# A change to a kernel

A Trainium2 kernel in raw Bass. Each change is traced through the code before it is run; then its result is given, and at the end why.

## The inputs

From the reference program:

~~~python
D_MODEL = 1024
BATCH = 1
SEQ = 256
DEPTH = 1
RET_HEADS = 4
RET_QK_DIM = 64
RET_V_DIM = 128
RET_CHUNK = 128
RET_WIDTH = RET_HEADS * RET_V_DIM
MOBA_HEADS = 8
MOBA_HEAD_DIM = 64
MOBA_WIDTH = MOBA_HEADS * MOBA_HEAD_DIM
MOBA_BLOCK = 256
MOBA_TOPK = 3
MOBA_QBLOCK = 64
REL_BUCKETS = 32
REL_MAX_DIST = 128
D_FF = -(-8 * D_MODEL // (3 * 256)) * 256
MIX_WIDTH = RET_WIDTH + MOBA_WIDTH
IN_COLS = 2 * RET_HEADS * RET_QK_DIM + 2 * RET_WIDTH + 3 * MOBA_WIDTH
EPS = 1e-6
ROPE_BASE = 10000.0
kernel_name = "hybrid_retention_moba_sandwich_block"
_drawn_inputs = setup_inputs
def setup_inputs(seed: int = 0) -> dict:
    key = jax.random.key(seed)
    ks = jax.random.split(key, 12)
    f32 = jnp.float32
    def w(k, shape, fan_in):
        return jax.random.normal(k, shape, f32) * fan_in ** -0.5
    def gain(k):
        return 1.0 + 0.02 * jax.random.normal(k, (DEPTH, D_MODEL), f32)
    return {
        "x": jax.random.normal(ks[0], (BATCH, SEQ, D_MODEL), f32),
        "w_in": w(ks[1], (DEPTH, D_MODEL, IN_COLS), D_MODEL),
        "w_out": w(ks[2], (DEPTH, MIX_WIDTH, D_MODEL), MIX_WIDTH),
        "pre_mix_norm": gain(ks[3]),
        "post_mix_norm": gain(ks[4]),
        "pre_ffn_norm": gain(ks[5]),
        "post_ffn_norm": gain(ks[6]),
        "rel_bias": 0.5 * jax.random.normal(ks[7], (REL_BUCKETS, MOBA_HEADS), f32),
        "w_gate": w(ks[8], (DEPTH, D_MODEL, D_FF), D_MODEL),
        "w_up": w(ks[9], (DEPTH, D_MODEL, D_FF), D_MODEL),
        "w_down": w(ks[10], (DEPTH, D_FF, D_MODEL), D_FF),
    }
def setup_inputs(seed=0):
    import zlib
    import numpy as np
    out = dict(_drawn_inputs(seed))
    spreads = {}
    factors = {'post_mix_norm': 3.484, 'pre_ffn_norm': 3.235, 'post_ffn_norm': 4.753}
    for name, (base, spread) in spreads.items():
        noise = np.random.default_rng([zlib.crc32(name.encode()), seed]).standard_normal(out[name].shape)
        drawn = base * np.exp(spread * noise) if base else spread * noise
        out[name] = __import__('jax').numpy.asarray(drawn.astype(out[name].dtype))
    for name, factor in factors.items():
        out[name] = (out[name] * factor).astype(out[name].dtype)
    return out
~~~

## The kernel

This version passes the check below. Parts that the changes do not touch are left out, as marked.

~~~python
import math
from contextlib import ExitStack
import numpy as np
import concourse.bass as bass
from concourse import mybir
F32 = mybir.dt.float32
F32R = mybir.dt.float32r
BF16 = mybir.dt.bfloat16
ALU = mybir.AluOpType
ACT = mybir.ActivationFunctionType
AX_X = mybir.AxisListType.X
P = 128
D = 1024
S = 256
NT = S // P
NK = D // P
RH, RD, RV = 4, 64, 128
MH, MD = 8, 64
MB = MH * MD // P
IN_COLS = 2 * RH * RD + 2 * RH * RV + 3 * MH * MD
DFF = -(-8 * D // (3 * 256)) * 256
EPS = 1e-6
BUCKETS, MAX_DIST = 32, 128
CW = 512
UNIT = 1024
RQK_COL, RV_COL, RG_COL, MQ_COL, MK_COL, MV_COL = range(6)
ORDER = [MQ_COL, MK_COL, MV_COL, RQK_COL, RV_COL, RG_COL]
NG = IN_COLS // CW
UPG = NK * CW // UNIT
KPU = UNIT // CW
N_IN = NG * UPG
# ... lines 32 to 44 stand in the diff
LO_UNITS = {16: [], 17: [21], 18: [22], 19: [23, 24]}
MASKED = 1e30
REV = 2 * P + S // 2
Q_T, K_T, S0, RQK_T = 6, 9, 10, 18
PT_LAG, PV_LAG = 2, 3
RS_SLOT = {19: [0], 20: [1, 2], 21: [3]}
# ... lines 51 to 56 stand in the diff
def hybrid_layer(nc, xt, x, g_post_mix, g_pre_ffn, g_post_ffn, rel_bias,
                 w_in, w_out, w_gu, w_dn, ident_c, rope_c, decay_c, bucket_c, bias_row, out):
    with ExitStack() as ctx:
        def sb(name, shape, dt=F32, scope=ctx):
            return scope.enter_context(nc.sbuf_tensor(name, shape, dt))
        def sem(name):
            return ctx.enter_context(nc.semaphore(name))
        raw = sb("raw", [P, RAW, UNIT])
        w_hi = sb("w_hi", [P, RING, UNIT], F32R)
        w_lo = sb("w_lo", [P, RING, UNIT], F32R)
        a_hi = sb("a_hi", [P, NK, S], F32R)
        a_lo = sb("a_lo", [P, NK, S], F32R)
        m_hi = sb("m_hi", [P, NK, S], F32R)
        m_lo = sb("m_lo", [P, NK, S], F32R)
        xs = sb("xs", [P, NT, D])
        xg = sb("xg", [P, NT, D])
        gm = sb("gm", [P, D])
        gp = sb("gp", [P, D])
# ... lines 75 to 84 stand in the diff
        RET_ = 4
        FACTORS = [(what, t) for what in (X_, RET_, MIX_, X1_, F_) for t in range(NT)]
        with ExitStack() as attn:
            v = sb("v", [P, NT, CW], scope=attn)
            rv = sb("rv", [P, NT, CW], scope=attn)
            decay = sb("decay", [P, RH, 3 * P], scope=attn)
            rope = sb("rope", [P, NT, 3, RD // 2], scope=attn)
# ... lines 92 to 103 left out
            with ExitStack() as late:
# ... lines 105 to 108 left out
                with ExitStack() as mid:
                    bias = sb("bias", [P, MH, S], scope=mid)
                    qT = sb("qT", [P, MB, S], scope=mid)
                    kT = sb("kT", [P, MB, S], scope=mid)
                    pr = sb("pr", [P, 3, 3 * P], scope=mid)
                    pT = sb("pT", [P, 2, 3 * P], scope=mid)
                with ExitStack() as tail:
                    ret = sb("ret", [P, NT, CW], scope=tail)
                    gate = sb("gate", [P, NT, CW], scope=tail)
                    mix = sb("mix", [P, NT, D], scope=tail)
# ... lines 119 to 128 stand in the diff
        bank45 = ctx.enter_context(nc.psum_tensor("bank45", [P, 2, CW], F32))
        bank67 = ctx.enter_context(nc.psum_tensor("bank67", [P, 2, CW], F32))
        pj = [bank01, bank23]
        wk = bank45
        po = bank67
        ro = bank01
        pm = [bank67, bank23]
# ... lines 136 to 141 stand in the diff
        warmed = sem("warmed")
        zeros_ready = sem("zeros_ready")
        hi_half = sem("hi_half")
        lo_half = sem("lo_half")
        hi_ready = sem("hi_ready")
        lo_ready = sem("lo_ready")
        w_used = sem("w_used")
        d_used = sem("d_used")
        xt_loaded = [sem(f"xt_loaded{i}") for i in range(NK // KPU)]
# ... lines 151 to 155 left out
        ident_loaded = sem("ident_loaded")
# ... lines 157 to 206 left out
        mixg_ready = sem("mixg_ready")
        mixn_ready = sem("mixn_ready")
        x1_ready = sem("x1_ready")
        gu_done = sem("gu_done")
        sil_ready = [sem(f"sil_ready{t}") for t in range(NT)]
        hid_ready = [sem(f"hid_ready{t}") for t in range(NT)]
# ... lines 213 to 230 stand in the diff
            return xT[:, NK + k * S:NK + (k + 1) * S]
        def wait_x_block(eng, k):
            if k == 0:
# ... lines 234 to 241 stand in the diff
            if t == 0:
                eng.wait_ge(proj_done, group + 1)
            else:
                eng.wait_ge(w_used, UPG * (group + 1))
        def wait_mixer(eng, t, c):
            if (t, c) == (1, 1):
# ... lines 248 to 270 stand in the diff
            for n in range(N_IN):
                if 5 <= n < 5 + NT:
                    sp.dma_start(xs[:, n - 5, :], x[(n - 5) * P:(n - 4) * P, :]).then_inc(x_loaded[n - 5], 16)
                if n == 6:
                    sp.dma_start(ident[:, :], ident_c).then_inc(ident_loaded, 16)
                if n < HALVED:
                    for i in range(KPU):
                        sp.dma_start(raw[:, n, i * CW:(i + 1) * CW], w_in[n][:, i * CW:(i + 1) * CW]
                                     ).then_inc(raw_half[n] if i == 0 else raw_loaded[n], 16)
                        if n == 0:
                            load_x(i, i + 1, xt_first if i == 0 else xt_loaded[0])
                        elif i == 0:
# ... lines 283 to 291 stand in the diff
                    sp.dma_start(decay[:, :, :], decay_c).then_inc(decay_loaded, 16)
                if n == 16:
                    sp.dma_start(gp[:, :], g_pre_ffn.broadcast_to([P, D])).then_inc(gp_loaded, 16)
                if n == 18:
                    sp.dma_start(gm[:, :], g_post_mix.broadcast_to([P, D])).then_inc(gm_loaded, 16)
# ... lines 297 to 318 stand in the diff
                    sp.dma_start(out[t * P:(t + 1) * P, c * CW:(c + 1) * CW],
                                 res[:, t, c * CW:(c + 1) * CW]).then_inc(out_stored, 16)
            sp.wait_ge(out_stored, 16 * 2 * NT)
        @block.gpsimd
        def _(pool):
            def factor(i):
                what, t = FACTORS[i]
                src = rms4[:, t, :] if what == RET_ else va[:, what, t:t + 1]
                dst = rs4[:, t, :] if what == RET_ else rstd[:, what, t:t + 1]
                pool.wait_ge(var_ready, i + 1)
                pool.tensor_tensor(dst, src, half[:, 0:src.shape[1]], ALU.pow).then_inc(rstd_ready, 1)
            pool.memset(rel[BUCKETS:BUCKETS + 1, :], 1.0).then_inc(rel_one, 1)
# ... lines 331 to 336 stand in the diff
            pool.dma_start(bias_row, brow[:, :]).then_inc(brow_stored, 16)
            for i in range(NT):
                factor(i)
            pool.wait_ge(brow_stored, 16)
            pool.wait_ge(x_lo, NK)
            pool.dma_start(bias[:, :, :], bass.AP(bias_row.tensor, 0, [[1, P], [REV, MH], [1, S]])
# ... lines 343 to 345 left out
            for t in range(NT):
                pool.wait_ge(x_loaded[t], 16)
                pool.tensor_tensor(xg[:, t, :], xs[:, t, :], gp[:, :], ALU.mult).then_inc(xg_ready, 1)
            pool.wait_ge(xg_ready, NT)
            pool.tensor_tensor(gp[:, :], gm[:, :], gp[:, :], ALU.mult).then_inc(xg_ready, 1)
# ... lines 351 to 353 left out
            for t in range(NT):
                for c in range(2):
                    cols = slice(c * CW, (c + 1) * CW)
                    pool.wait_ge(mixn_ready, 2 * t + c + 1)
                    pool.tensor_tensor(xs[:, t, cols], xs[:, t, cols], mix[:, t, cols], ALU.add
                                       ).then_inc(x1_ready, 1)
                factor(FACTORS.index((X1_, t)))
            for t in range(NT):
                factor(FACTORS.index((F_, t)))
        @block.scalar
        def _(act):
            def hi_in(n):
                wait_raw(act, n)
                if n >= RING:
# ... lines 368 to 378 stand in the diff
            for i in range(NK // KPU):
                for k in range(KPU * i, KPU * (i + 1)):
                    if i < HALVED:
                        cols = slice(k % KPU * CW, (k % KPU + 1) * CW)
                        if k % KPU == 0:
                            act.wait_ge(raw_half[i], 16)
                        else:
                            wait_raw(act, i)
                        act.activation(w_hi[:, i, cols], raw[:, i, cols], ACT.Copy
                                       ).then_inc(hi_half if k % KPU == 0 else hi_ready, 1)
                    wait_x_block(act, k)
                    act.activation(a_hi[:, k, :], x_block(k), ACT.Copy, scale=gain(k)).then_inc(x_hi, 1)
# ... lines 391 to 393 left out
            def rows_out(dst, group, scale, done):
                for t in range(NT):
                    wait_projection(act, group, t)
                    act.activation(dst[:, t, :], pj[group % 2][:, t, :], ACT.Copy,
                                   scale=scale(t)).then_inc(done, 1)
            def turned_out(dst, src, turned, done, order=lambda ap: ap):
                for t in range(NT):
                    act.wait_ge(turned, t + 1)
# ... lines 402 to 406 left out
            for u in range(N_IN):
# ... lines 408 to 419 left out
                if u == 0:
                    act.wait_ge(brow_done, 1)
                    act.activation(brow[:, :], wk[0:MH, 0, 0:REV], ACT.Copy).then_inc(brow_ready, 1)
                if u < NT:
                    act.wait_ge(w_used, 1)
# ... lines 425 to 449 left out
            for t in range(NT):
                wait_projection(act, NG - 1, t)
                act.activation(gate[:, t, :], pj[1][:, t, :], ACT.Silu, scale=r_x(t)).then_inc(gate_ready, 1)
# ... lines 453 to 469 left out
            def x1_squares(t):
                for c in range(2):
                    act.wait_ge(x1_ready, 2 * t + c + 1)
                    squares(X1_, t, c, xs[:, t, c * CW:(c + 1) * CW])
            mixer_squares(0, 0)
            mixer_squares(0, 1)
            mixer_squares(1, 0)
# ... lines 477 to 544 stand in the diff
            def small(ins):
                steps[0] += 1
                ins.then_inc(stat, 1)
                dve.wait_ge(stat, steps[0])
            def lo_in(n):
                dve.wait_ge(hi_ready, n + 1)
                dve.tensor_tensor(w_lo[:, n % RING, :], raw[:, n % RAW, :],
                                  w_hi[:, n % RING, :].bitcast(F32), ALU.subtract).then_inc(lo_ready, 1)
# ... lines 553 to 556 left out
            dve.memset(junk[:, 0:CW // 2], 0.0).then_inc(zeros_ready, 1)
            for i in range(NK // KPU):
                for k in range(KPU * i, KPU * (i + 1)):
                    if i < HALVED:
                        cols = slice(k % KPU * CW, (k % KPU + 1) * CW)
                        dve.wait_ge(hi_half if k % KPU == 0 else hi_ready, i + 1)
                        dve.tensor_tensor(w_lo[:, i, cols], raw[:, i, cols], w_hi[:, i, cols].bitcast(F32),
                                          ALU.subtract).then_inc(lo_half if k % KPU == 0 else lo_ready, 1)
                    wait_x_block(dve, k)
                    dve.wait_ge(x_hi, k + 1)
                    dve.scalar_tensor_tensor(out=a_lo[:, k, :], in0=x_block(k), scalar=gain(k),
                                             in1=a_hi[:, k, :].bitcast(F32), op0=ALU.mult,
                                             op1=ALU.subtract).then_inc(x_lo, 1)
# ... lines 570 to 572 left out
            def rotary(t):
                half = RD // 2
                r = rstd[:, X_, t:t + 1]
                src = pj[1][:, t, :].rearrange("p (n d) -> p n d", d=half)
                halves = pj[1][:, t, :].rearrange("p (n a d) -> p n a d", a=2, d=half)
                turned = rot_b[:, :].rearrange("p (n a d) -> p n a d", a=2, d=half)
# ... lines 579 to 589 left out
            def logits(h):
# ... lines 591 to 593 left out
                for t, (a, b) in enumerate([(0, P), (P, 3 * P)]):
                    ins = dve.tensor_tensor_reduce(out=pr[:, h % 3, a:b], in0=wk[:, 0, a:b],
# ... lines 596 to 599 left out
            for u in range(N_IN):
# ... lines 601 to 641 left out
                if u == MIX_T + 1:
# ... lines 643 to 655 left out
                    for t in range(NT):
                        wait_factor(dve, RET_, t)
                        dve.tensor_tensor(ret[:, t, :].rearrange("p (h e) -> p h e", e=RV),
                                          ro[:, t, :].rearrange("p (h e) -> p h e", e=RV),
                                          rs4[:, t, :].unsqueeze(2).broadcast_to([P, RH, RV]),
                                          ALU.mult).then_inc(ret_ready, 1)
# ... lines 662 to 676 left out
            def scaled(t):
                if t == 0:
                    dve.wait_ge(xg_ready, NT + 1)
                for c in range(2):
                    cols = slice(c * CW, (c + 1) * CW)
# ... lines 682 to 693 left out
                for c in range(2):
                    cols = slice(c * CW, (c + 1) * CW)
                    dve.scalar_tensor_tensor(out=xg[:, t, cols], in0=mix[:, t, cols],
                                             scalar=rstd[:, MIX_, t:t + 1], in1=xg[:, t, cols],
                                             op0=ALU.mult, op1=ALU.add).then_inc(hg_ready, 1)
# ... lines 699 to 704 left out
            def residual(t):
                for c in range(2):
                    cols = slice(c * CW, (c + 1) * CW)
                    dve.scalar_tensor_tensor(out=mix[:, t, cols], in0=pm[t][:, c, :],
                                             scalar=rstd[:, MIX_, t:t + 1], in1=gm[:, cols],
                                             op0=ALU.mult, op1=ALU.mult).then_inc(mixn_ready, 1)
# ... lines 711 to 772 stand in the diff
                    cols = slice(c * CW, (c + 1) * CW)
                    if c == 0:
# ... lines 775 to 782 stand in the diff
                    cols = slice(c * CW, (c + 1) * CW)
                    dve.scalar_tensor_tensor(out=res[:, t, cols], in0=res[:, t, cols],
                                             scalar=rstd[:, F_, t:t + 1], in1=xs[:, t, cols],
                                             op0=ALU.mult, op1=ALU.add).then_inc(res_ready, 1)
        @block.tensor
        def _(pe):
            def product(acc, hi, lo, wh, wl, first, last):
                pe.matmul(acc, hi, wh, start=first, stop=False)
                pe.matmul(acc, hi, wl, start=False, stop=False)
                return pe.matmul(acc, lo, wh, start=False, stop=last)
            def tile(t):
                return slice(t * P, (t + 1) * P)
            def turn(dst, src, blocks, done):
                for b in range(blocks):
                    ins = pe.transpose(dst[:, b * P:(b + 1) * P], src[:, b * P:(b + 1) * P], ident[:, :])
                ins.then_inc(done, 1)
# ... lines 799 to 802 left out
            def first_unit(u):
                for i in range(KPU):
                    k, cols = KPU * u + i, slice(i * CW, (i + 1) * CW)
                    pe.wait_ge(hi_half if i == 0 else hi_ready, u + 1)
# ... lines 807 to 810 left out
                    pe.wait_ge(lo_half if i == 0 else lo_ready, u + 1)
# ... lines 812 to 815 left out
                    for t in range(NT):
                        ins = pe.matmul(pj[0][:, t, :], a_lo[:, k, tile(t)], w_hi[:, u, cols],
                                        start=False, stop=(k == NK - 1))
                        if t == 0 and k == NK - 1:
                            ins.then_inc(proj_done, 1)
                ins.then_inc(w_used, 1)
            def head_rows(h):
                return slice(64 * (h % 2), 64 * (h % 2) + 64)
            for u in range(N_IN):
# ... lines 825 to 827 left out
                else:
                    pe.wait_ge(lo_ready, u + 1)
                for t in range(0 if u < HALVED else NT):
# ... lines 831 to 839 left out
                    for i in range(KPU):
# ... lines 841 to 843 left out
                        ins = product(pj[g % 2][:, t, :], a_hi[:, k, tile(t)], a_lo[:, k, tile(t)],
                                      w_hi[:, u % RING, i * CW:(i + 1) * CW],
                                      w_lo[:, u % RING, i * CW:(i + 1) * CW],
                                      first=(k == 0), last=(k == NK - 1))
# ... lines 848 to 867 left out
                if 0 <= u - S0 < MH:
                    h = u - S0
                    rows, b = head_rows(h), h // 2
# ... lines 871 to 884 left out
                if 0 <= u - (S0 + PV_LAG) < MH:
                    h = u - (S0 + PV_LAG)
                    cols = slice(h * MD, (h + 1) * MD)
# ... lines 888 to 898 left out
                for h in RS_SLOT.get(u, []):
                    rows, b = head_rows(h), h // 2
# ... lines 901 to 909 left out
                    pe.matmul(wk[:, RS_BANK[h], 2 * P:3 * P], rT[rows, 2 + b, tile(1)],
                              rT[rows, b, tile(1)], start=True, stop=True).then_inc(rs_done, 1)
                for h in RPV_SLOT.get(u, []):
                    cols = slice(h * RV, (h + 1) * RV)
# ... lines 914 to 925 left out
            def mixer(t, part, c, between=None):
                for i in range(4 * part, 4 * part + 4):
                    k, n = WOUT_K[i], N_IN + i
                    if t == 0:
                        pe.wait_ge(lo_ready, n + 1)
                    ins = product(pm[t][:, c, :], m_hi[:, k, tile(t)], m_lo[:, k, tile(t)],
                                  w_hi[:, n % RING, c * CW:(c + 1) * CW],
                                  w_lo[:, n % RING, c * CW:(c + 1) * CW],
                                  first=(i == 0), last=(i == N_OUT - 1))
                    if t == 1 and c == 1:
                        ins.then_inc(w_used, 1)
# ... lines 937 to 952 left out
            def turn_scaled(t, c):
                pe.wait_ge(hg_ready, 2 * t + c + 1)
                if t == 1:
                    pe.wait_ge(alo_ready, c + 1)
                turn(ph[:, c, :], xg[:, t, c * CW:(c + 1) * CW], 4, hg_turned)
# ... lines 958 to 977 stand in the diff
                    elif s == GU - 1:
# ... lines 979 to 1029 stand in the diff
                   / np.float32(math.log(MAX_DIST / exact)) * np.float32(BUCKETS - exact)).astype(np.int32)
    return np.where(n < exact, n, np.minimum(far, BUCKETS - 1))
def _constants():
    ident = np.eye(P, dtype=np.float32)
    half = RD // 2
    inv = np.float32(10000.0) ** (-np.arange(half, dtype=np.float32) / np.float32(half))
# ... lines 1036 to 1045 left out
    past = n >= 0
    bucket[_bucket(np.maximum(n, 0))[past], np.arange(REV)[past]] = -1.0
    bucket[BUCKETS, ~past] = MASKED
    return {"ident_c": ident, "rope_c": rope, "decay_c": decay, "bucket_c": bucket}
def _laid_out(i):
    def a(name):
# ... lines 1052 to 1059 stand in the diff
        "x": x,
        "g_post_mix": a("post_mix_norm"),
        "g_pre_ffn": a("pre_ffn_norm"),
        "g_post_ffn": a("post_ffn_norm"),
# ... lines 1064 to 1071 stand in the diff
    from concourse.bass_utils import run_bass_kernel_spmd
    arrays = {k: np.ascontiguousarray(v) for k, v in {**_laid_out(inputs), **_constants()}.items()}
    nc = bacc.Bacc("TRN2", target_bir_lowering=False, num_devices=1)
    args = {k: nc.dram_tensor(f"in_{k}", v.shape, mybir.dt.from_np(v.dtype), kind="ExternalInput").ap()
            for k, v in arrays.items()}
    args["bias_row"] = nc.dram_tensor("bias_row", (MH, REV), F32, kind="Internal").ap()
# ... lines 1078 to 1081 left out
~~~

## The check

Each version is built for the chip and then run in the instruction-level simulator with its race detector on. The run must end, and the outputs must be finite and agree with the reference within bounds. A version can fail by a data race, a semaphore race, a deadlock, NaN or inf, wrong values, a read of memory that it has not written, or a refusal by the build. The simulator fills memory that was never written with NaN and refuses most reads of bytes that still belong to an earlier tile. The race detector takes semaphore waits and drains, with what follows from them, as order. Queue order serves between TensorE's matmuls and transposes, except in the row-tile case below; on another engine it does not order a compute instruction's write after an earlier compute instruction's read, whatever the distance. It also counts as data races, when nothing orders them, two engines on one PSUM bank and 32-partition quadrant, reads included; two matmuls from different row tiles of one tiling mode into one bank and quadrant; and two Pool instructions in which different Q7 cores both read or both write the same 16 partitions, the cores being counted from each operand's start partition. A wait on an engine's compute instruction covers its earlier compute instructions. Most reads of SBUF or PSUM bytes last written under another tensor's name are refused, padding included.

## Change 1, to the kernel above

~~~diff
--- before.py
+++ after.py
@@ -32,13 +32,13 @@
 WOUT_K = [4, 5, 6, 7, 0, 1, 2, 3]
 N_OUT = len(WOUT_K)
 FG = 256
-NF = DFF // FG
 GU = NK * 2 * FG // UNIT
-DN = FG * D // (P * UNIT)
-PER = GU + DN
+FIRST = FG // P
+NB = DFF // P
 RAW = 6
 RING = 8
 DRING = 4
+HBUF = 4
 HALVED = 4
 WARM = 10
 LEAD = 5
@@ -51,6 +51,13 @@
 RS_BANK = [0, 0, 1, 0]
 RPV_SLOT = {21: [0, 1], 22: [2, 3]}
 MIX_T = 22
+BASE = N_IN + N_OUT + GU
+FFN = [("gu", 2 * b + i) for b in (FIRST,) for i in range(2)] + [("dn", b) for b in range(FIRST)]
+for _b in range(FIRST + 1, NB):
+    FFN += [("gu", 2 * _b), ("gu", 2 * _b + 1), ("dn", _b - 1)]
+FFN += [("dn", NB - 1)]
+N_ALL = BASE + len(FFN)
+LEAD_FFN = 6
 def backwards(ap):
     *outer, (step, n) = [list(d) for d in ap.ap]
     return bass.AP(ap.tensor, ap.offset + (n - 1) * step, [*outer, [-step, n]])
@@ -75,10 +82,14 @@
         gf = sb("gf", [P, D])
         junk = sb("junk", [P, CW])
         ident = sb("ident", [P, P])
+        ones = sb("ones", [P, P])
+        diag = sb("diag", [P, NT, P])
+        r_row = sb("r_row", [P, S])
         ms = sb("ms", [P, 4, NT, 2])
         va = sb("va", [P, 4, NT])
         rstd = sb("rstd", [P, 4, NT])
         nq = sb("nq", [P, NT])
+        rf = sb("rf", [P, NT])
         half = sb("half", [P, RH])
         warm = sb("warm", [P, RH])
         X_, MIX_, X1_, F_ = range(4)
@@ -119,10 +130,11 @@
         with ExitStack() as ffn:
             d_hi = sb("d_hi", [P, DRING, UNIT], F32R, scope=ffn)
             d_lo = sb("d_lo", [P, DRING, UNIT], F32R, scope=ffn)
-            h_hi = sb("h_hi", [P, NT, DN, P], F32R, scope=ffn)
-            h_lo = sb("h_lo", [P, NT, DN, P], F32R, scope=ffn)
-            sil = sb("sil", [P, NT, FG], scope=ffn)
-            hid = sb("hid", [P, NT, FG], scope=ffn)
+            h_hi = sb("h_hi", [P, HBUF, S], F32R, scope=ffn)
+            h_lo = sb("h_lo", [P, HBUF, S], F32R, scope=ffn)
+            zed = sb("zed", [P, 2, S], scope=ffn)
+            sil = sb("sil", [P, 2, S], scope=ffn)
+            hid = sb("hid", [P, 2, S], scope=ffn)
             res = sb("res", [P, NT, D], scope=ffn)
         bank01 = ctx.enter_context(nc.psum_tensor("bank01", [P, 2, CW], F32))
         bank23 = ctx.enter_context(nc.psum_tensor("bank23", [P, 2, CW], F32))
@@ -136,6 +148,8 @@
         ph = bank45
         pg = bank01
         pt = bank45
+        pb = [bank01, bank45]
+        pr_row = bank67
         pf = [bank67, bank23]
         raw_half = [sem(f"raw_half{i}") for i in range(HALVED)]
         raw_loaded = [sem(f"raw_loaded{i}") for i in range(RAW)]
@@ -213,18 +227,24 @@
         h_turned = [sem(f"h_turned{t}") for t in range(NT)]
         hhi_ready = [sem(f"hhi_ready{t}") for t in range(NT)]
         hlo_ready = [sem(f"hlo_ready{t}") for t in range(NT)]
-        dn_done = sem("dn_done")
+        ones_ready = sem("ones_ready")
+        diag_ready = sem("diag_ready")
+        row_done = sem("row_done")
+        row_ready = sem("row_ready")
+        rf_ready = sem("rf_ready")
+        z_ready = sem("z_ready")
+        s_ready = sem("s_ready")
+        hb_ready = sem("hb_ready")
+        hbhi_ready = sem("hbhi_ready")
+        hblo_ready = sem("hblo_ready")
         f_done = sem("f_done")
         res_part = sem("res_part")
         res_ready = sem("res_ready")
         out_stored = sem("out_stored")
-        def gu_n(g, s):
-            return N_IN + N_OUT + GU + PER * (g - 1) + s
-        def dn_n(g, j):
-            if isinstance(g, int) and g == NF - 1:
-                return N_IN + N_OUT + GU + PER * g + j
-            return N_IN + N_OUT + GU + PER * g + GU + j
-        assert PER == RAW
+        def unit_n(kind, i):
+            return BASE + FFN.index((kind, i))
+        def w_place(kind, i):
+            return N_IN + N_OUT + (GU if kind == "gu" else 0) + i - (2 * FIRST if kind == "gu" else 0)
         def gain(k):
             return xT[:, k:k + 1]
         def x_block(k):
@@ -234,8 +254,8 @@
                 eng.wait_ge(xt_first, 16)
             elif k == 1 or k % KPU == 0:
                 eng.wait_ge(xt_loaded[k // KPU], 16)
-        def wait_raw(eng, n, rounds=0):
-            eng.wait_ge(raw_loaded[n % RAW], 16 * rounds + 16 * (n // RAW + 1))
+        def wait_raw(eng, n):
+            eng.wait_ge(raw_loaded[n % RAW], 16 * (n // RAW + 1))
         def wait_factor(eng, what, t):
             eng.wait_ge(rstd_ready, FACTORS.index((what, t)) + 1)
         def wait_projection(eng, group, t):
@@ -248,23 +268,18 @@
                 eng.wait_ge(w_used, N_IN + N_OUT)
             else:
                 eng.wait_ge(wm_done, 2 * t + c + 1)
-        def wait_gate_up(eng, g, t):
+        def wait_gate_up(eng, t):
             if t == 0:
-                eng.wait_ge(gu_done, g + 1)
+                eng.wait_ge(gu_done, 1)
             else:
-                eng.wait_ge(w_used, GU * g + (N_IN + N_OUT + GU))
-        def wait_down(eng, g, t):
-            if t == 0:
-                eng.wait_ge(dn_done, g + 1)
-            else:
-                eng.wait_ge(d_used, DN * g + DN)
+                eng.wait_ge(w_used, BASE)
         block = ctx.enter_context(nc.Block())
         @block.sync
         def _(sp):
-            def load(n, slot, src):
-                if not (isinstance(n, int) and n < RAW):
+            def load(n, src):
+                if n >= RAW:
                     sp.wait_ge(lo_ready, n - RAW + 1)
-                sp.dma_start(raw[:, slot, :], src).then_inc(raw_loaded[slot], 16)
+                sp.dma_start(raw[:, n % RAW, :], src).then_inc(raw_loaded[n % RAW], 16)
             def load_x(k0, k1, done):
                 a, b = (NK + k0 * S if k0 else 0), NK + k1 * S
                 sp.dma_start(xT[:, a:b], xt[:, a:b]).then_inc(done, 16)
@@ -283,9 +298,9 @@
                             load_x(KPU * n, KPU * (n + 1), xt_loaded[n])
                 elif n < NK // KPU:
                     load_x(KPU * n, KPU * (n + 1), xt_loaded[n])
-                    load(n, n % RAW, w_in[n])
+                    load(n, w_in[n])
                 else:
-                    load(n, n % RAW, w_in[n])
+                    load(n, w_in[n])
                 if n == 12:
                     sp.dma_start(rope[:, :, :, :], rope_c).then_inc(rope_loaded, 16)
                 if n == 15:
@@ -297,22 +312,11 @@
                 if n == 20:
                     sp.dma_start(gf[:, :], g_post_ffn.broadcast_to([P, D])).then_inc(gf_loaded, 16)
             for i in range(N_OUT):
-                load(N_IN + i, (N_IN + i) % RAW, w_out[i])
-            base = N_IN + N_OUT
-            for s in range(GU):
-                load(base + s, (base + s) % RAW, w_gu[s])
-            def group(g, n0):
-                for s in range(GU):
-                    load(gu_n(g, s), (n0 + s) % RAW, w_gu[GU * g + s])
-                for j in range(DN):
-                    load(dn_n(g - 1, j), (n0 + GU + j) % RAW, w_dn[DN * (g - 1) + j])
-            group(1, gu_n(1, 0))
-            group(2, gu_n(2, 0))
-            with sp.Fori(3, NF - 1, 2) as g:
-                group(g, gu_n(3, 0))
-                group(g + 1, gu_n(4, 0))
-            for j in range(DN):
-                load(dn_n(NF - 1, j), dn_n(NF - 1, j) % RAW, w_dn[DN * (NF - 1) + j])
+                load(N_IN + i, w_out[i])
+            for i in range(GU):
+                load(N_IN + N_OUT + i, w_gu[i])
+            for i, (kind, of) in enumerate(FFN):
+                load(BASE + i, w_gu[GU - 2 * FIRST + of] if kind == "gu" else w_dn[of])
             for t in range(NT):
                 for c in range(2):
                     sp.wait_ge(res_ready, 2 * t + c + 1)
@@ -331,6 +335,7 @@
             pool.wait_ge(rel_one, 1)
             pool.memset(half[:, :], -0.5).then_inc(half_ready, 1)
             pool.wait_ge(half_ready, 1)
+            pool.memset(ones[:, :], 1.0).then_inc(ones_ready, 1)
             pool.dma_start(rel[0:BUCKETS, :], rel_bias).then_inc(rel_loaded, 16)
             pool.dma_start(bucket[:, :], bucket_c).then_inc(rel_loaded, 16)
             pool.wait_ge(brow_ready, 1)
@@ -368,11 +373,11 @@
                     act.wait_ge(w_used, n - RING + 1)
                 act.activation(w_hi[:, n % RING, :], raw[:, n % RAW, :], ACT.Copy).then_inc(hi_ready, 1)
             squared = [0]
-            def squares(what, t, c, src):
+            def squares(what, t, c, src, scale=1.0 / math.sqrt(D)):
                 if squared[0]:
                     act.wait_ge(sq_done, squared[0])
                 squared[0] += 1
-                act.activation(junk[:, 0:CW], src, ACT.Square, scale=1.0 / math.sqrt(D),
+                act.activation(junk[:, 0:CW], src, ACT.Square, scale=scale,
                                accum_out=ms[:, what, t, c:c + 1]).then_inc(sq_done, 1)
             act.wait_ge(half_ready, 1)
             act.activation(warm[:, :], half[:, :], ACT.Copy).then_inc(warmed, 1)
@@ -477,68 +482,75 @@
             a_hi_part(0, 0)
             mixer_squares(1, 1)
             a_hi_part(0, 1)
-            def hi_gu(g, s, g0):
-                n0 = gu_n(g0, s)
-                wait_raw(act, n0, g - g0)
-                a0 = N_IN + N_OUT + GU * g0 + s
-                act.wait_ge(w_used, N_IN + N_OUT + GU * g + s - RING + 1)
-                act.activation(w_hi[:, a0 % RING, :], raw[:, n0 % RAW, :], ACT.Copy).then_inc(hi_ready, 1)
-            def hi_dn(g, j, g0):
-                n0 = dn_n(g0, j)
-                wait_raw(act, n0, g - g0)
-                if not (isinstance(g, int) and DN * g + j < DRING):
-                    act.wait_ge(d_used, DN * g + j - DRING + 1)
-                act.activation(d_hi[:, (DN * g0 + j) % DRING, :], raw[:, n0 % RAW, :], ACT.Copy
-                               ).then_inc(hi_ready, 1)
-            def silu(g, t):
-                wait_gate_up(act, g, t)
-                if not (isinstance(g, int) and g == 0):
-                    act.wait_ge(hid_ready[t], g)
+            def hi_ffn(i):
+                kind, of = FFN[i]
+                n = BASE + i
+                wait_raw(act, n)
+                if kind == "gu":
+                    place = w_place(kind, of)
+                    act.wait_ge(w_used, place - RING + 1)
+                    act.activation(w_hi[:, place % RING, :], raw[:, n % RAW, :], ACT.Copy).then_inc(hi_ready, 1)
+                else:
+                    if of >= DRING:
+                        act.wait_ge(d_used, of - DRING + 1)
+                    act.activation(d_hi[:, of % DRING, :], raw[:, n % RAW, :], ACT.Copy).then_inc(hi_ready, 1)
+            def silu_rows(t):
+                wait_gate_up(act, t)
                 act.activation(sil[:, t, :], pg[:, t, 0:FG], ACT.Silu, scale=rstd[:, X1_, t:t + 1]
                                ).then_inc(sil_ready[t], 1)
-            def h_hi_part(g, t):
-                act.wait_ge(h_turned[t], g + 1)
-                if not (isinstance(g, int) and g == 0):
-                    wait_down(act, g - 1, t)
-                act.activation(h_hi[:, t, :, :], pt[:, t, 0:FG].rearrange("p (b i) -> p b i", i=P),
+            def h_hi_rows(t):
+                act.wait_ge(h_turned[t], 1)
+                act.activation(h_hi[:, 0:FIRST, t * P:(t + 1) * P],
+                               pt[:, t, 0:FG].rearrange("p (b i) -> p b i", i=P),
                                ACT.Copy).then_inc(hhi_ready[t], 1)
-            def group(g, g0, more=True):
-                if more:
-                    for s in range(GU - 1):
-                        hi_gu(g + 1, s, g0 + 1)
-                silu(g, 0)
-                h_hi_part(g - 1, 1)
-                if more:
-                    hi_gu(g + 1, GU - 1, g0 + 1)
-                for j in range(DN):
-                    hi_dn(g, j, g0)
-                silu(g, 1)
-                h_hi_part(g, 0)
-            hi_gu(1, 0, 1)
+            def diagonal(t):
+                wait_factor(act, X1_, t)
+                if t == 0:
+                    act.wait_ge(ident_loaded, 16)
+                act.activation(diag[:, t, :], ident[:, :], ACT.Copy, scale=rstd[:, X1_, t:t + 1]
+                               ).then_inc(diag_ready, 1)
+            def silu_block(b):
+                i = b - FIRST
+                act.wait_ge(z_ready, i + 1)
+                if i < 2:
+                    act.wait_ge(hid_ready[i], 1)
+                else:
+                    act.wait_ge(hb_ready, i - 1)
+                act.activation(sil[:, b % 2, :], zed[:, b % 2, :], ACT.Silu).then_inc(s_ready, 1)
+            def h_hi_block(b):
+                act.wait_ge(hb_ready, b - FIRST + 1)
+                if b >= HBUF:
+                    act.wait_ge(d_used, b - HBUF + 1)
+                act.activation(h_hi[:, b % HBUF, :], hid[:, b % 2, :], ACT.Copy).then_inc(hbhi_ready, 1)
+            hi_ffn(0)
             a_hi_part(1, 0)
-            hi_gu(1, 1, 1)
+            hi_ffn(1)
             a_hi_part(1, 1)
             x1_squares(0)
-            hi_gu(1, 2, 1)
-            wait_factor(act, X1_, 0)
-            silu(0, 0)
-            hi_gu(1, 3, 1)
+            hi_ffn(2)
+            diagonal(0)
+            silu_rows(0)
+            hi_ffn(3)
             x1_squares(1)
-            hi_dn(0, 0, 0)
-            wait_factor(act, X1_, 1)
-            silu(0, 1)
-            h_hi_part(0, 0)
-            hi_dn(0, 1, 0)
-            group(1, 1)
-            with act.Fori(2, NF - 2, 2) as g:
-                group(g, 2)
-                group(g + 1, 3)
-            group(NF - 1, NF - 1, more=False)
-            h_hi_part(NF - 1, 1)
+            hi_ffn(4)
+            diagonal(1)
+            silu_rows(1)
+            h_hi_rows(0)
+            hi_ffn(5)
+            h_hi_rows(1)
+            for b in range(FIRST, NB):
+                nxt = LEAD_FFN + 3 * (b - FIRST)
+                silu_block(b)
+                for i in range(nxt, min(nxt + 2, len(FFN))):
+                    hi_ffn(i)
+                h_hi_block(b)
+                for i in range(nxt + 2, min(nxt + 3, len(FFN))):
+                    hi_ffn(i)
+            act.wait_ge(rf_ready, 1)
             for t in range(NT):
                 for c in range(2):
                     act.wait_ge(f_done, 2 * t + c + 1)
-                    squares(F_, t, c, pf[t][:, c, :])
+                    squares(F_, t, c, pf[t][:, c, :], scale=rf[:, t:t + 1])
         @block.vector
         def _(dve):
             steps = [0]
@@ -711,62 +723,77 @@
             dve.wait_ge(gm_loaded, 16)
             scaled(0)
             scaled(1)
-            def lo_gu(g, s, g0):
-                n0 = gu_n(g0, s)
-                slot = (N_IN + N_OUT + GU * g0 + s) % RING
-                dve.wait_ge(hi_ready, gu_n(g, s) + 1)
-                dve.tensor_tensor(w_lo[:, slot, :], raw[:, n0 % RAW, :], w_hi[:, slot, :].bitcast(F32),
+            def lo_ffn(i):
+                kind, of = FFN[i]
+                n = BASE + i
+                dve.wait_ge(hi_ready, n + 1)
+                slot = w_place(kind, of) % RING if kind == "gu" else of % DRING
+                hi, lo = (w_hi, w_lo) if kind == "gu" else (d_hi, d_lo)
+                dve.tensor_tensor(lo[:, slot, :], raw[:, n % RAW, :], hi[:, slot, :].bitcast(F32),
                                   ALU.subtract).then_inc(lo_ready, 1)
-            def lo_dn(g, j, g0):
-                n0 = dn_n(g0, j)
-                slot = (DN * g0 + j) % DRING
-                dve.wait_ge(hi_ready, dn_n(g, j) + 1)
-                dve.tensor_tensor(d_lo[:, slot, :], raw[:, n0 % RAW, :], d_hi[:, slot, :].bitcast(F32),
-                                  ALU.subtract).then_inc(lo_ready, 1)
-            def hidden(g, t):
-                dve.wait_ge(sil_ready[t], g + 1)
-                if not (isinstance(g, int) and g == 0):
-                    dve.wait_ge(h_turned[t], g)
-                dve.scalar_tensor_tensor(out=hid[:, t, :], in0=pg[:, t, FG:2 * FG],
-                                         scalar=rstd[:, X1_, t:t + 1], in1=sil[:, t, :],
-                                         op0=ALU.mult, op1=ALU.mult).then_inc(hid_ready[t], 1)
-            def h_lo_part(g, t):
-                dve.wait_ge(hhi_ready[t], g + 1)
-                dve.tensor_tensor(h_lo[:, t, :, :], pt[:, t, 0:FG].rearrange("p (b i) -> p b i", i=P),
-                                  h_hi[:, t, :, :].bitcast(F32), ALU.subtract).then_inc(hlo_ready[t], 1)
-            def group(g, g0, more=True):
-                if more:
-                    for s in range(GU - 1):
-                        lo_gu(g + 1, s, g0 + 1)
-                hidden(g, 0)
-                h_lo_part(g - 1, 1)
-                if more:
-                    lo_gu(g + 1, GU - 1, g0 + 1)
-                for j in range(DN):
-                    lo_dn(g, j, g0)
-                hidden(g, 1)
-                h_lo_part(g, 0)
+            def hidden_rows(t):
+                dve.wait_ge(sil_ready[t], 1)
+                dve.tensor_tensor(hid[:, t, :], pg[:, t, FG:2 * FG], sil[:, t, :], ALU.mult
+                                  ).then_inc(hid_ready[t], 1)
+            def h_lo_rows(t):
+                dve.wait_ge(hhi_ready[t], 1)
+                dve.tensor_tensor(h_lo[:, 0:FIRST, t * P:(t + 1) * P],
+                                  pt[:, t, 0:FG].rearrange("p (b i) -> p b i", i=P),
+                                  h_hi[:, 0:FIRST, t * P:(t + 1) * P].bitcast(F32), ALU.subtract
+                                  ).then_inc(hlo_ready[t], 1)
+            def z_block(b):
+                i = b - FIRST
+                dve.wait_ge(w_used, w_place("gu", 2 * b) + 1)
+                if i >= 2:
+                    dve.wait_ge(s_ready, i - 1)
+                dve.tensor_tensor(zed[:, b % 2, :], pb[b % 2][:, 0, 0:S], r_row[:, :], ALU.mult
+                                  ).then_inc(z_ready, 1)
+            def hidden_block(b):
+                i = b - FIRST
+                dve.wait_ge(w_used, w_place("gu", 2 * b + 1) + 1)
+                dve.wait_ge(s_ready, i + 1)
+                if i < 2:
+                    dve.wait_ge(h_turned[i], 1)
+                else:
+                    dve.wait_ge(hblo_ready, i - 1)
+                dve.tensor_tensor(hid[:, b % 2, :], pb[b % 2][:, 1, 0:S], sil[:, b % 2, :], ALU.mult
+                                  ).then_inc(hb_ready, 1)
+            def h_lo_block(b):
+                dve.wait_ge(hbhi_ready, b - FIRST + 1)
+                dve.tensor_tensor(h_lo[:, b % HBUF, :], hid[:, b % 2, :], h_hi[:, b % HBUF, :].bitcast(F32),
+                                  ALU.subtract).then_inc(hblo_ready, 1)
             residual(0)
             a_lo_part(1, 0)
-            lo_gu(1, 0, 1)
+            lo_ffn(0)
             a_lo_part(1, 1)
             residual(1)
             factor(X1_, 0, 10)
-            lo_gu(1, 1, 1)
-            hidden(0, 0)
-            lo_gu(1, 2, 1)
-            lo_gu(1, 3, 1)
+            lo_ffn(1)
+            lo_ffn(2)
+            hidden_rows(0)
+            lo_ffn(3)
             factor(X1_, 1, 12)
-            lo_dn(0, 0, 0)
-            hidden(0, 1)
-            h_lo_part(0, 0)
-            lo_dn(0, 1, 0)
-            group(1, 1)
-            with dve.Fori(2, NF - 2, 2) as g:
-                group(g, 2)
-                group(g + 1, 3)
-            group(NF - 1, NF - 1, more=False)
-            h_lo_part(NF - 1, 1)
+            lo_ffn(4)
+            hidden_rows(1)
+            h_lo_rows(0)
+            wait_factor(dve, X1_, NT - 1)
+            dve.tensor_scalar(rf[:, :], rstd[:, X1_, :], 1.0 / math.sqrt(D), None, ALU.mult).then_inc(rf_ready, 1)
+            lo_ffn(5)
+            h_lo_rows(1)
+            dve.wait_ge(row_done, 1)
+            dve.tensor_copy(r_row[:, :], pr_row[:, 0, 0:S]).then_inc(row_ready, 1)
+            dve.wait_ge(row_ready, 1)
+            for b in range(FIRST, NB):
+                nxt = LEAD_FFN + 3 * (b - FIRST)
+                z_block(b)
+                for i in range(nxt, min(nxt + 1, len(FFN))):
+                    lo_ffn(i)
+                hidden_block(b)
+                for i in range(nxt + 1, min(nxt + 2, len(FFN))):
+                    lo_ffn(i)
+                h_lo_block(b)
+                for i in range(nxt + 2, min(nxt + 3, len(FFN))):
+                    lo_ffn(i)
             dve.wait_ge(gf_loaded, 16)
             for t in range(NT):
                 for c in range(2):
@@ -775,8 +802,9 @@
                         dve.wait_ge(sq_done, 13 + 2 * t)
                     else:
                         factor(F_, t, 14 + 2 * t)
-                    dve.tensor_tensor(res[:, t, cols], pf[t][:, c, :], gf[:, cols], ALU.mult
-                                      ).then_inc(res_part, 1)
+                    dve.scalar_tensor_tensor(out=res[:, t, cols], in0=pf[t][:, c, :],
+                                             scalar=rstd[:, X1_, t:t + 1], in1=gf[:, cols],
+                                             op0=ALU.mult, op1=ALU.mult).then_inc(res_part, 1)
                 wait_factor(dve, F_, t)
                 dve.wait_ge(res_part, 2 * t + 2)
                 for c in range(2):
@@ -958,20 +986,18 @@
             mixer(1, 1, 0).then_inc(wm_done, 1)
             mixer(1, 1, 1, between=lambda: turn_scaled(0, 0))
             turn_scaled(0, 1)
-            def gate_up(g, t, g0, hook=None):
-                if not (isinstance(g, int) and g == 0):
-                    pe.wait_ge(hid_ready[t], g)
+            def gate_up_rows(t, hook=None):
                 for s in range(GU):
-                    a0 = N_IN + N_OUT + GU * g0 + s
+                    n = N_IN + N_OUT + s
                     if t == 0:
-                        pe.wait_ge(lo_ready, (gu_n(g, s) if g0 else N_IN + N_OUT + s) + 1)
+                        pe.wait_ge(lo_ready, n + 1)
                     for i in range(KPU):
                         k = KPU * s + i
-                        if g0 == 0 and k % 4 == 0:
+                        if k % 4 == 0:
                             pe.wait_ge(alo_ready, 2 * t + k // 4 + 1)
                         ins = product(pg[:, t, :], a_hi[:, k, tile(t)], a_lo[:, k, tile(t)],
-                                      w_hi[:, a0 % RING, i * CW:(i + 1) * CW],
-                                      w_lo[:, a0 % RING, i * CW:(i + 1) * CW],
+                                      w_hi[:, n % RING, i * CW:(i + 1) * CW],
+                                      w_lo[:, n % RING, i * CW:(i + 1) * CW],
                                       first=(k == 0), last=(k == NK - 1))
                     if t == 1:
                         ins.then_inc(w_used, 1)
@@ -979,51 +1005,74 @@
                         ins.then_inc(gu_done, 1)
                     if hook:
                         hook(s)
-            def turn_hidden(g, t):
-                pe.wait_ge(hid_ready[t], g + 1)
-                if not (isinstance(g, int) and g == 0):
-                    pe.wait_ge(hlo_ready[t], g)
-                turn(pt[:, t, :], hid[:, t, :], DN, h_turned[t])
-            def down(g, t, g0, last=False):
-                pe.wait_ge(hlo_ready[t], g + 1)
-                if g0 == 0:
+            def turn_rows(t):
+                pe.wait_ge(hid_ready[t], 1)
+                turn(pt[:, t, :], hid[:, t, :], FIRST, h_turned[t])
+            def factor_row():
+                pe.wait_ge(ones_ready, 1)
+                pe.wait_ge(diag_ready, NT)
+                pe.wait_ge(x1_ready, 2)
+                pe.matmul(pr_row[:, 0, 0:S], ones[:, :], diag[:, :, :].rearrange("p t i -> p (t i)"),
+                          start=True, stop=True).then_inc(row_done, 1)
+            def turned_block(b, up):
+                i = b - FIRST
+                n, slot = unit_n("gu", 2 * b + up), w_place("gu", 2 * b + up) % RING
+                if i == 0:
+                    pe.wait_ge(hid_ready[up], 1)
+                elif i == 1:
+                    pe.wait_ge(hlo_ready[up], 1)
+                elif up:
+                    pe.wait_ge(hb_ready, i - 1)
+                else:
+                    pe.wait_ge(z_ready, i - 1)
+                pe.wait_ge(lo_ready, n + 1)
+                acc = pb[b % 2][:, up, 0:S]
+                for k in range(NK):
+                    wh, wl = w_hi[:, slot, k * P:(k + 1) * P], w_lo[:, slot, k * P:(k + 1) * P]
+                    pe.matmul(acc, wh, a_hi[:, k, :], start=(k == 0), stop=False)
+                    pe.matmul(acc, wh, a_lo[:, k, :], start=False, stop=False)
+                    ins = pe.matmul(acc, wl, a_hi[:, k, :], start=False, stop=(k == NK - 1))
+                ins.then_inc(w_used, 1)
+            def down(b, t, c):
+                n = unit_n("dn", b)
+                if b < FIRST:
+                    pe.wait_ge(hlo_ready[t], 1)
+                else:
+                    pe.wait_ge(hblo_ready, b - FIRST + 1)
+                if b == 0:
                     pe.wait_ge(x1_ready, 2 * t + 2)
-                for c in range(2):
-                    for j in range(DN):
-                        slot = (DN * g0 + j) % DRING
-                        if t == 0 and c == 0:
-                            pe.wait_ge(lo_ready, dn_n(g, j) + 1)
-                        ins = product(pf[t][:, c, :], h_hi[:, t, j, :], h_lo[:, t, j, :],
-                                      d_hi[:, slot, c * CW:(c + 1) * CW],
-                                      d_lo[:, slot, c * CW:(c + 1) * CW],
-                                      first=(g0 == 0 and j == 0), last=(last and j == DN - 1))
-                        if t == 1 and c == 1 and not last:
-                            ins.then_inc(d_used, 1)
-                    if last:
-                        ins.then_inc(f_done, 1)
-                if t == 0 and not last:
-                    ins.then_inc(dn_done, 1)
-            def group(g, g0):
-                gate_up(g, 0, g0)
-                turn_hidden(g - 1, 1)
-                down(g - 1, 0, g0 - 1)
-                gate_up(g, 1, g0)
-                turn_hidden(g, 0)
-                down(g - 1, 1, g0 - 1)
+                    pe.wait_ge(row_ready, 1)
+                pe.wait_ge(lo_ready, n + 1)
+                ins = product(pf[t][:, c, :], h_hi[:, b % HBUF, tile(t)], h_lo[:, b % HBUF, tile(t)],
+                              d_hi[:, b % DRING, c * CW:(c + 1) * CW], d_lo[:, b % DRING, c * CW:(c + 1) * CW],
+                              first=(b == 0), last=(b == NB - 1))
+                return ins
+            def down_block(b):
+                for t in range(NT):
+                    for c in range(2):
+                        ins = down(b, t, c)
+                ins.then_inc(d_used, 1)
             def scaled_hook(s):
                 if s >= 2:
                     turn_scaled(1, s - 2)
-            gate_up(0, 0, 0, hook=scaled_hook)
-            gate_up(0, 1, 0)
-            turn_hidden(0, 0)
-            group(1, 1)
-            with pe.Fori(2, NF - 2, 2) as g:
-                group(g, 2)
-                group(g + 1, 3)
-            group(NF - 1, NF - 1)
-            turn_hidden(NF - 1, 1)
-            down(NF - 1, 0, NF - 1, last=True)
-            down(NF - 1, 1, NF - 1, last=True)
+            gate_up_rows(0, hook=scaled_hook)
+            gate_up_rows(1)
+            turn_rows(0)
+            turned_block(FIRST, 0)
+            turn_rows(1)
+            factor_row()
+            turned_block(FIRST, 1)
+            for b in range(FIRST):
+                down_block(b)
+            for b in range(FIRST + 1, NB):
+                turned_block(b, 0)
+                turned_block(b, 1)
+                if b < NB - 1:
+                    down_block(b - 1)
+            for t in range(NT):
+                for c in range(2):
+                    down(NB - 2, t, c)
+                    down(NB - 1, t, c).then_inc(f_done, 1)
 def _bucket(n):
     exact = BUCKETS // 2
     far = exact + (np.log(np.maximum(n, 1).astype(np.float32) / np.float32(exact))
@@ -1052,8 +1101,9 @@
         return np.asarray(i[name])
     x = a("x")[0]
     w_in = a("w_in")[0].reshape(UPG, KPU, P, NG, CW)[:, :, :, ORDER]
-    gate = a("w_gate")[0].reshape(GU, KPU, P, NF, FG)
-    up = a("w_up")[0].reshape(GU, KPU, P, NF, FG)
+    gate, up = a("w_gate")[0], a("w_up")[0]
+    rows = np.stack([gate[:, :FG], up[:, :FG]], 1).reshape(GU, KPU, P, 2 * FG).transpose(0, 2, 1, 3)
+    turned = np.stack([gate, up], 1).reshape(NK, P, 2, NB, P)[:, :, :, FIRST:].transpose(3, 2, 1, 0, 4)
     return {
         "xt": np.concatenate([a("pre_mix_norm")[0].reshape(NK, P).T,
                               x.T.reshape(NK, P, S).transpose(1, 0, 2).reshape(P, NK * S)], 1),
@@ -1064,8 +1114,8 @@
         "rel_bias": a("rel_bias"),
         "w_in": w_in.transpose(3, 0, 2, 1, 4).reshape(N_IN, P, UNIT),
         "w_out": a("w_out")[0].reshape(NK, P, D)[WOUT_K],
-        "w_gu": np.stack([gate, up], 4).transpose(3, 0, 2, 1, 4, 5).reshape(NF * GU, P, UNIT),
-        "w_dn": a("w_down")[0].reshape(NF * DN, P, D),
+        "w_gu": np.concatenate([rows.reshape(GU, P, UNIT), turned.reshape(2 * (NB - FIRST), P, UNIT)]),
+        "w_dn": a("w_down")[0].reshape(NB, P, D),
     }
 def kernel(**inputs):
     import concourse.bacc as bacc
~~~

### Trace

1. Hunks in order.
 - Constants: `NF`, `DN` and `PER` go; `FIRST`, `NB`, `HBUF=4`, `FFN`, `BASE` and `LEAD_FFN` come.
 - SBUF: `ones`, `diag`, `r_row` and `rf` in `ctx`. In `ffn`, `h_hi`/`h_lo` grow, `zed` is new, and `sil`, `hid` and `res` move.
 - PSUM names: `pb` = bank01/bank45, `pr_row` = bank67.
 - Semaphores: `dn_done` goes; `row_done`, `z_ready`, `s_ready`, `hb_ready` and others come.
 - sync: a flat load list replaces the Fori.
 - gpsimd: a memset of `ones`.
 - scalar: `hi_ffn`, `diagonal`, `silu_block`, `h_hi_block`; a scale argument on `squares`.
 - vector: `lo_ffn`, `z_block`, `hidden_block`, `h_lo_block`, `rf`, `r_row`.
 - tensor: `factor_row`, `turned_block`, `down_block`.
 - Host: a new `w_gu` layout.

2. Numbers. DFF = 2816, NB = 22, GU = 4, N_IN = 24, N_OUT = 8, BASE = 36. FFN = gu4, gu5, dn0, dn1, gu6, gu7, dn2, gu8, gu9, dn3, ... , dn20, dn21, which is 4+57+1 = 62 entries. `w_gu` holds 4+40 units; the load index 4-4+of gives 4 for gu4 and 43 for gu43. In range.

3. Does the conversion order match between engines? ACT does ffn 0..5 before its loop, DVE too. Trip b=2 handles 6, 7, 8 on both. The middle trip b=10 handles 30, 31, 32. b=20 handles 60, 61, and b=21 nothing. `load` for n=42 (ffn 6) waits for lo_ready 37, which is lo_ffn(0). The order holds.

4. Weight slots. gu4 has place 36, slot 4, and waits w_used ≥ 29. gate_up_rows leaves w_used at 36; turned_block(2,0) makes it 37, which z_block(2) awaits (`w_place+1` = 37). gu43 has place 75 and z/hidden waits reach 75 and 76. For dn, of=4 waits d_used ≥ 1 and down_block(0) gives that; dn21 waits d_used ≥ 18, while down_block runs up to b=19 and gives 20. No shortage.

5. Can the loops deadlock? Trip b=2: PE turned_block(2,0) needs lo_ready 37, then z_ready 1, s_ready 1, hi 6 and 7, lo 6, hidden_block after w_used 38 and s_ready 1, then hb_ready 1, h_hi, h_lo. PE turned_block(4,0) needs z_ready 1, and up needs hb_ready 1. At b=21, h_hi_block waits d_used ≥ 18; PE does down_block(19) inside trip 20, and down_block(20) is replaced by the final pairs. hbhi, hblo and f_done follow. No cycle.

6. PSUM reuse. turned_block(2,0) writes bank 0 after hid_ready[0], which follows the `sil_ready[0]` wait, so both readers are done. turned_block(3,up) writes bank 4 or 5 after hlo_ready[up], covering ACT and DVE reads of `pt`. factor_row writes bank 6 after `x1_ready` 2, which follows residual(0). down(0,0,0) starts on it after `row_ready`. Zero regions: each accumulator has its own bank. Closed.

7. Arithmetic. ones.T @ diag gives r_j on every partition. Gate is scaled before Silu, by `rstd[:, X1_, t:t + 1]` in the rows path and by `r_row` in the block path, while up stays unscaled in both the rows path and the block path. The missing r is restored by `rf` in the squares and by `scalar=rstd[:, X1_, ...]` in `res`. turned_block output is [feature, token], so `h_hi` is the right stationary operand. DVE inputs take one PSUM tensor each. Legal and consistent.

8. `ones` is written on Pool after the half_ready wait; PE waits `ones_ready`. `diag` waits the ident load and factor X1. `rf` waits X1 t=1. Each has its writer.

9. Space in bytes. ctx: raw 24576, w 65536, a/m 32768, xs/xg 16384, gm/gp/gf 12288, junk 2048, ident+ones 1024, diag 1024, r_row 1024, small ones about 256: 156928. ffn: d 32768, h 8192, zed/sil/hid 6144, res 8192: 55296. Sum 212224, against about 212992 (the Trainium skill's SBUF page: about 208 KiB usable). It fits narrowly. The attn total is not printed; its end must stay under 56064 from the scope base.

10. Which old bytes do the moved tensors overlay? Offsets from the scope base, if scopes stack: before, sil at 36864 and hid at 38912. Now h_hi 32768, h_lo 36864, zed 40960, sil 43008, hid 45056, res 47104. The old scope has `mix` in `tail`, at X+8192 where X is where mid and tail begin; mix[:,1] is X+12288 to X+16384.

11. What orders the first write of sil[0] against the last accesses of mix[:,1]? ACT: x1_squares(0), hi_ffn(2), diagonal(0), silu_rows(0). diagonal waits the X1 t=0 factor, so DVE's var_ready increment, issued after residual(1), covers that writer. Pool, though, runs add(0,0), add(0,1), factor X1 0, and only then `pool.tensor_tensor(xs[:, t, cols], xs[:, t, cols], mix[:, t, cols], ALU.add)` for t=1. gu_done comes from PE, whose waits here (lo_ready, alo_ready, hg_ready) do not include x1_ready 3 or 4. hidden_rows(0) writes hid[0] with no x1_ready 4 either; that wait is only in x1_squares(1), later on ACT. So Pool's read of mix[:,1] is unordered with sil[0] and hid[0].

12. Do the bytes meet? The earlier version had the same missing order and was clean, so mix[:,1] avoided 36864-37888 and 38912-39936: X ≤ 20480 or X ≥ 27648. Live under mid are v, rv, decay, rope (15104) plus at least rT (4 blocks of 256, 4096) and rot_b (2048), used while pr and pT are live. That gives X ≥ 21248, hence X ≥ 27648. Mid is 24064 bytes (8192+4096+4096+4608+3072), so fitting needs X ≤ 32000. For X from 27648 to 31744 mix[:,1] meets sil[0] at 43008-44032; up to 32000 it meets hid[0] at 45056. Every X in the range overlaps. The sizes of rT and rot_b are in left-out lines and are inferred from their uses.

13. Correction to a possible relief: hi_ffn(3) and later come after silu_rows(0), so their waits do not help. Other d_hi and d_lo first slots lie at 0-8 KiB and 16-24 KiB, below mix.

14. Weighing. Synchronisation within the new pipeline closes everywhere. The forecast fault is the moved `sil`/`hid` overlaying `mix[:, 1]` while Pool may still read it, a data race. It rests on the stacked layout and an inferred X; a layout that does not fit would be a refusal instead, and a lower X would pass.

Verdict before the run: it fails with a data race (chance of passing: 42 in 100).

### Result

The version failed with a data race.

~~~text
RaceCondition: Single-core race (core 0)
WRITE(hid) without proper synchronization with prior op READ(mix) which is Pool instruction #25, but this WRITE is only synchronized with Pool instructions through #24.
Prior Instruction I-309 :  PL TensorTensor wait:S[mixn_ready]>=3 out=[dt.float32@xs_set+1024:[[2048, 128], [1, 512]]] in=[dt.float32@xs_set+1024:[[2048, 128], [1, 512]], dt.float32@mix_set+1024:[[2048, 128], [1, 512]]] op=AluOpType.add  update:S[x1_ready]++1
Current Instruction I-1142 : DVE TensorTensor wait:S[sil_ready0]>=1 out=[dt.float32@hid_set:[[512, 128], [1, 256]]] in=[dt.float32@bank01_set+256:[[1024, 128], [1, 256]], dt.float32@sil_set:[[512, 128], [1, 256]]] op=AluOpType.mult  update:S[hid_ready0]++1
~~~

## Trying a fix

Step 11 found this: Pool #25, waiting `mixn_ready` >= 3, reads `mix[:, 1, 0:512]`, while `hid[0]`'s write knows Pool only through #24. Waiting for `x1_ready` 4 in `silu_rows` orders `sil[0]` directly and `hid[0]` through `sil_ready[0]`; a wait in `hidden_rows` would leave `sil[0]` out.

~~~diff
--- before.py
+++ after.py
@@ -496,4 +496,5 @@
                     act.activation(d_hi[:, of % DRING, :], raw[:, n % RAW, :], ACT.Copy).then_inc(hi_ready, 1)
             def silu_rows(t):
+                act.wait_ge(x1_ready, 2 * NT)
                 wait_gate_up(act, t)
                 act.activation(sil[:, t, :], pg[:, t, 0:FG], ACT.Silu, scale=rstd[:, X1_, t:t + 1]
~~~

`x1_ready` 4 covers both of Pool's reads of `mix[:, 1]`, and the order reaches DVE through `sil_ready[0]`. No cycle should arise: `residual(1)` and `factor(X1_, 0, 10)` precede `hidden_rows(0)` on DVE, and their Scalar inputs precede `silu_rows(0)`. No space changes. The later counts of `w_used`, `d_used`, `hb_ready` and `z_ready` close when recounted. The remaining risk is an overlay with left-out tensors, or numerics, which the first fault hid. Chance of passing: 85 in 100.

The patched version passed the check.

The pass confirms that `x1_ready` 4 in `silu_rows` orders Pool's reads before the row writes without a deadlock; the patched version was not run on a chip. The patch cures the fault, with more order than needed: if step 12's layout holds, a wait for `x1_ready` 3 in `hidden_rows` would likely do. It gives up overlap of `silu_rows(0)` with the second row tile's adds. That `sil[0]` needed it is unproven.

## Why change 1 failed

The rule comes from the check: a write needs order after another engine's earlier read of the same bytes, whatever names the two tiles carry. Before the change the address alone protected these lines, since the wait was missing there too. The Trainium skill's overview page calls unsynced access to the same memory a real hazard; a chip could add half-overwritten values into `xs` (not run).

The trace in hindsight. Steps 10 to 12 decided it. One clause in step 11 is false: the wait for `x1_ready` 4 is not only in `x1_squares(1)`, since PE's `down(0, 1, c)` waits for it too; that wait comes after the row writes, so the forecast stands. The recounts agree: 62 entries, 156928 + 55296 = 212224, mid 24064, X at most 32000. Step 12 rested on guessed sizes of `rT` and `rot_b` and on stacked scopes. The result supports it: the message names `hid` and not the earlier `sil[0]` write, so X likely lies from 31744 to 32000, inside the range given. The refusal for space that steps 9 and 14 left open did not occur, and neither did the pass at a lower X. The patched version's pass bears out steps 4 to 6: no second fault stood behind the first.

To carry over. When tiles in a scope that reuses another scope's bytes are added, grow or change order, recompute each tile's offset. Then check that the first write to each range is ordered, by waits or drains and what follows from them, after the last reads and writes of the old tile there, on every engine. Between TensorE's matmuls and transposes queue order serves, except for two matmuls from different row tiles of one tiling mode into one PSUM bank and quadrant.
